# Hybrid attention layer with top-4 mixture of experts and gated tail

A Trainium2 kernel in raw Bass, and a series of changes to it. Each change is traced through the code, then its result is given.

The kernel runs one layer over 512 tokens: a mixing stage, routing of each token to 4 of 32 experts, and a gated, normalized tail. Five engine programs inside one `nc.Block()` are ordered by semaphores alone. For each expert block the sync engine streams weights into `w1q` and `w2h`, the scalar engine (`split_hi`) and the vector engine (`split_lo`) split 16 weight pieces into a ring of four `WS` slots, and the tensor engine multiplies them quarter by quarter into PSUM. The gpsimd engine builds the constants, gathers each block's rows from `f_rows` into `XG`, and at the end gathers expert rows from `y_rows` into `yg`. The tail then adds the gathered rows into `H`, transposes each tile, multiplies by `wpg`, and normalizes into `OUTB` for the store.

## The inputs

The reference program's inputs, by name, type and shape:

~~~text
x: float32 [1, 512, 1024]
p: float32 [1, 1, 512, 256]
g_mix: float32 [1, 1024]
w_in: float32 [1, 1024, 3088]
w_gla_gate: float32 [1, 16, 256]
b_gla_gate: float32 [1, 256]
g_gla_norm: float32 [1, 128]
w_out: float32 [1, 1024, 1024]
g_ffn: float32 [1, 1024]
w_router: float32 [1, 1024, 32]
b_router: float32 [1, 32]
w1: float32 [1, 32, 1024, 2048]
b1: float32 [1, 32, 2048]
w2: float32 [1, 32, 1024, 1024]
b2: float32 [1, 32, 1024]
w_ple_gate: float32 [1, 1024, 1024]
w_ple_proj: float32 [1, 256, 1024]
g_ple: float32 [1, 1024]
g_final: float32 [1024]
~~~

## The kernel

This version passes the check below. Parts that the changes do not touch are left out, as marked.

~~~python
from contextlib import ExitStack
import concourse.bass as bass
from concourse import mybir
F32 = mybir.dt.float32
I32 = mybir.dt.int32
U32 = mybir.dt.uint32
U8 = mybir.dt.uint8
F32R = mybir.dt.float32r
ALU = mybir.AluOpType
ACT = mybir.ActivationFunctionType
AX = mybir.AxisListType
P = 128
SEQ = 512
D = 1024
NT = SEQ // P
NC = D // P
HD = 64
MH = 8
GH = 4
GC = 64
RANK = 16
TAU = 16.0
NE = 32
TOPK = 4
CAP = 96
NEXTRA = SEQ * TOPK // CAP
NBLK = NE + NEXTRA
NTAB = NBLK + 1
MAXFULL = (SEQ - 1) // CAP
LIMIT = 7.0
ALPHA = 1.702
EPS = 1e-6
MASKED = -1.0e30
WU = 6
PIECES = 16
RING = 4
SWI = 8
PLE = 256
def hybrid_layer(nc, x, p, g_mix, w_in, w_gla_gate, b_gla_gate, g_gla_norm, w_out, g_ffn, w_router, b_router,
                 w1, b1, w2, b2, w_ple_gate, w_ple_proj, g_ple, g_final, out):
    ctx = ExitStack()
    with ctx:
        def sb(name, shape, dt=F32):
            return ctx.enter_context(nc.sbuf_tensor(name, shape, dt))
        def sem(name):
            return ctx.enter_context(nc.semaphore(name))
        f_rows = nc.dram_tensor("f_rows", (SEQ, D), F32, kind="Internal").ap()
        y_rows = nc.dram_tensor("y_rows", (NBLK * CAP, D), F32, kind="Internal").ap()
        ple_rows = nc.dram_tensor("ple_rows", (SEQ, D), F32, kind="Internal").ap()
        W = sb("W", [P, 24576])
        w1q = W[:, 0:16384].rearrange("p (q c n) -> p q c n", q=4, c=NC)
        w2h = W[:, 16384:24576].rearrange("p (f n) -> p f n", f=NC)
        def in_w(at, *shape):
            n = 1
            for s in shape:
                n *= s
            v = W[:, at:at + n]
            return v.rearrange("p (a b) -> p a b", a=shape[0]) if len(shape) == 2 else v
# ... lines 59 to 69 left out
        G = in_w(20480, 2, SEQ)
# ... lines 71 to 77 left out
        H = sb("H", [P, NT, D])
# ... lines 79 to 97 left out
        L = sb("L", [P, NT, NE])
# ... lines 99 to 117 left out
        def scope(*shapes):
            with ExitStack() as held_here:
                return [held_here.enter_context(nc.sbuf_tensor(name, shape, dt)) for name, shape, dt in shapes]
# ... lines 121 to 126 left out
        AT, OMS = AT[:], OMS[:]
# ... lines 128 to 136 left out
        ON = M[:, 3072:3584]
        st = M[:, 3584:5632].rearrange("p (c h n) -> p c h n", c=8, h=2)
        F = M[:, 5632:6656]
# ... lines 140 to 153 left out
        HIDT = M2[:, 0:768].rearrange("p (f j) -> p f j", f=NC)
        T1, T2, SIG = M2[0:CAP, 768:1024], M2[0:CAP, 1024:1280], M2[0:CAP, 1280:1536]
        HIDr = M2[0:CAP, 1536:2560]
        YR = M2[0:CAP, 2560:3584]
        XTf = M2[:, 3584:4352].rearrange("p (c j) -> p c j", c=NC)
        XG = M2[0:CAP, 4352:5376]
        TL, wpg = scope(("TL", [P, 10080], F32), ("wpg", [P, 2, NC, 512], F32))
        SG = TL[:, 0:2048].rearrange("p (b n) -> p b n", b=2)
        OUTB = TL[:, 2048:4096].rearrange("p (b n) -> p b n", b=2)
        ps = ctx.enter_context(nc.psum_tensor("ps", [P, 8, 512], F32))
# ... lines 164 to 250 left out
        xh_ready = sem("xh_ready")
        xl_ready = sem("xl_ready")
        bb_hi = sem("bb_hi")
        bb_ready = sem("bb_ready")
# ... lines 255 to 258 left out
        piece_used = sem("piece_used")
        w2_used = sem("w2_used")
        h1_done = sem("h1_done")
        moe_step = sem("moe_step")
        glu_min = sem("glu_min")
        sig_done = sem("sig_done")
        hid_ready = sem("hid_ready")
        th_done = sem("th_done")
        ht_out = sem("ht_out")
        y_done = sem("y_done")
        yr_out = sem("yr_out")
        y_stored = sem("y_stored")
        yg_in = [sem(f"yg_in{t}") for t in range(NT)]
        tail_in = sem("tail_in")
        h2_ready = sem("h2_ready")
        h2t_done = sem("h2t_done")
        h2t_out = sem("h2t_out")
        gm_done = sem("gm_done")
        gm_sig = sem("gm_sig")
        h3_ready = sem("h3_ready")
        h3_ss = sem("h3_ss")
        h3_ms = sem("h3_ms")
        h3_rs = sem("h3_rs")
        o_ready = sem("o_ready")
        o_stored = [sem("o_stored0"), sem("o_stored1")]
        CH = [("qk_g", 1536), ("v_g", 2048), ("q", 0), ("k", 512), ("v", 1024), ("r", 2560)]
        w_in_v = w_in[0].rearrange("(c p) n -> p c n", p=P)
        GRP_AG = 8
        GRP_GATE = 9
        GRP = {"qk_g": 11, "v_g": 15, "q": 19, "k": 23, "ktok": 27, "v": 29, "r": 33}
        NGRP = 37
        slope = [2.0 ** (-8.0 * (h + 1) / MH) for h in range(MH)]
        dbase = [0, 128, 384, 768]
        def load_expert(sp, b, e, guard):
            for u in range(WU):
                if u < 4:
                    if guard:
                        sp.wait_ge(w_lo, b * PIECES + (4 * (u + 1) - PIECES))
                    src = w1[0, bass.ds(e, 1), :, u * 512:(u + 1) * 512].rearrange("o (c p) n -> p (o c) n", p=P)
                    sp.dma_start(w1q[:, u], src).then_inc(w_in_s[u], 16)
                else:
                    k = u - 4
                    if guard:
                        sp.wait_ge(w2_used, b * 2 + (k - 1))
                    src = w2[0, bass.ds(e, 1), k * 512:(k + 1) * 512, :].rearrange("o (c p) n -> p (o c) n", p=P)
                    sp.dma_start(w2h[:, 4 * k:4 * k + 4], src).then_inc(w_in_s[u], 16)
        def extra_blocks(eng, body):
            n = eng.value_load(tab[0:1, NEXTRA:NEXTRA + 1], min_val=0, max_val=NEXTRA)
            with eng.If(n > 0):
                with eng.Fori(0, n) as i:
                    body(i)
            return n
        block = ctx.enter_context(nc.Block())
        @block.sync
        def _(sp):
            for t in range(NT):
                sp.dma_start(H[:, t], x[0, t * P:(t + 1) * P, :]).then_inc(x_in[t], 16)
            sp.dma_start(vraw[0:8, :], g_mix[0].rearrange("(c p) -> c p", p=P)).then_inc(vec_in, 16)
            sp.dma_start(vraw[8:16, :], g_ffn[0].rearrange("(c p) -> c p", p=P)).then_inc(vec_in, 16)
            sp.dma_start(vraw[16:18, :], b_gla_gate[0].rearrange("(c p) -> c p", p=P)).then_inc(vec_in, 16)
            sp.dma_start(vraw[18:19, :], g_gla_norm).then_inc(vec_in, 16)
            sp.dma_start(wag[:], w_in_v[:, :, 3072:3088]).then_inc(vec_in, 16)
            for i in range(2):
                sp.dma_start(wst[:, i], w_in_v[:, :, CH[i][1]:CH[i][1] + 512]).then_inc(wst_in[i], 16)
            for i in range(2, 6):
                sp.wait_ge(proj, GRP[CH[i - 2][0]] + 4)
                sp.dma_start(wst[:, i % 2], w_in_v[:, :, CH[i][1]:CH[i][1] + 512]).then_inc(wst_in[i % 2], 16)
            sp.wait_ge(zero_ready, 1)
            sp.dma_start(y_rows[NE * CAP:, :].rearrange("(i r) n -> r i n", r=CAP), zero.unsqueeze(1).to_broadcast([CAP, NEXTRA, D])).then_inc(y_zeroed, 16)
            wo_v = w_out[0].rearrange("(c p) n -> p c n", p=P)
            for n in range(2):
                sp.wait_ge(proj, GRP[CH[4 + n][0]] + 4)
                sp.dma_start(wst[:, n], wo_v[:, :, n * 512:(n + 1) * 512]).then_inc(wst_in[n], 16)
            sp.wait_ge(tg_done, NT)
            sp.wait_ge(on_ready, NT)
            load_expert(sp, 0, 0, False)
            sp.wait_ge(ple_ready, NT)
            for t in range(NT):
                sp.dma_start(ple_rows[t * P:(t + 1) * P, :], pleo[:, t]).then_inc(ple_stored, 16)
            with sp.Fori(1, NE) as b:
                load_expert(sp, b, b, True)
            sp.wait_ge(tab_ready, 1)
            def body(i):
                e = sp.value_load(tab[0:1, bass.ds(i, 1)], min_val=0, max_val=NE - 1)
                load_expert(sp, i + NE, e, True)
            n = extra_blocks(sp, body)
            sp.wait_ge(piece_used, (n + NE) * PIECES)
            wg_v = w_ple_gate[0].rearrange("(c p) n -> p c n", p=P)
            for i in range(2):
                sp.dma_start(wpg[:, i], wg_v[:, :, i * 512:(i + 1) * 512]).then_inc(wst_in[i], 16)
            sp.wait_ge(w2_used, (n + NE) * 2)
            sp.dma_start(ple_in, ple_rows.rearrange("(t p) n -> p t n", p=P)).then_inc(tail_in, 16)
            sp.dma_start(gfin, g_final.partition_broadcast(P)).then_inc(tail_in, 16)
            for t in range(NT):
                sp.wait_ge(o_ready, t + 1)
                sp.dma_start(out[0, t * P:(t + 1) * P, :], OUTB[:, t % 2]).then_inc(o_stored[t % 2], 16)
            for i in range(2):
                sp.wait_ge(o_stored[i], 16 * (NT // 2))
        @block.gpsimd
        def _(pool):
            made = [0]
            def link(ins):
                made[0] += 1
                ins.then_inc(pool_step, 1)
                pool.wait_ge(pool_step, made[0])
            consts_made = [0]
            def const(ins):
                consts_made[0] += 1
                ins.then_inc(consts, 1)
                pool.wait_ge(consts, consts_made[0])
            pool.dma_start(wgate[:], w_gla_gate[0]).then_inc(small_in, 16)
            pool.dma_start(wr[:], w_router[0].rearrange("(c p) n -> p c n", p=P)).then_inc(small_in, 16)
            pool.dma_start(brow[:], b_router).then_inc(small_in, 16)
            link(pool.memset(ident[:], 0.0))
            const(pool.affine_select(out=ident[:], in_=ident[:], compare_op=ALU.not_equal, fill=1.0, base=0,
                               pattern=[[-1, P]], channel_multiplier=1))
            const(pool.memset(mhalf[:], -0.5))
            pool.wait_ge(x_rstd, 1)
            pool.tensor_tensor(rstd[:, 0:NT], ss[:, 0:NT], mhalf[:, 0:NT], ALU.pow).then_inc(rstd_ready, 1)
            pool.wait_ge(rstd_ready, 1)
            link(pool.memset(ones[:], 1.0))
            const(pool.affine_select(out=before[:], in_=ones[:], compare_op=ALU.is_gt, fill=0.0, base=0,
                               pattern=[[1, P]], channel_multiplier=-1))
            link(pool.memset(keep, 1.0))
            const(pool.memset(keep[:, 0:SEQ:GC], 0.0))
            link(pool.iota(dist[:, 0:512], [[0, GH], [1, P]], base=1, channel_multiplier=-1, allow_small_or_imprecise_dtypes=True))
            link(pool.tensor_scalar(dist[:, 0:512], dist[:, 0:512], 0.0, None, ALU.max))
            link(pool.tensor_scalar(dist[:, 0:512], dist[:, 0:512], 1.0, None, ALU.min))
            for h in range(GH):
                link(pool.memset(dist[0:GC, h * P + GC:(h + 1) * P], 0.0))
            link(pool.tensor_copy(chunk_ok[:], dist[:, 0:512].rearrange("p (h q) -> p h q", h=GH)))
            for t in range(NT):
                n = (t + 1) * P
                dt_ = dist[:, dbase[t]:dbase[t] + n]
                link(pool.iota(dt_, [[1, n]], base=-t * P, channel_multiplier=-1, allow_small_or_imprecise_dtypes=True))
                const(pool.affine_select(out=dt_, in_=dt_, compare_op=ALU.is_ge, fill=MASKED * 256.0, base=t * P,
                                   pattern=[[-1, n]], channel_multiplier=1))
            const(pool.iota(it_j[:], [[1, CAP]], base=0, channel_multiplier=0, allow_small_or_imprecise_dtypes=True))
            const(pool.iota(it_b[:], [[1, NTAB]], base=0, channel_multiplier=0, allow_small_or_imprecise_dtypes=True))
            const(pool.iota(tok[:], [[P, NT]], base=0, channel_multiplier=1, allow_small_or_imprecise_dtypes=True))
            for h in range(GH):
                lo = 64 * (1 - h % 2)
                const(pool.memset(qz[lo:lo + 64, h, :], 0.0))
            const(pool.memset(st[:, 0], 0.0))
            const(pool.memset(AT, 0.0))
            pool.memset(zero, 0.0).then_inc(zero_ready, 1)
            def go_rstd(t):
                pool.wait_ge(go_ss, t + 1)
                pool.tensor_tensor(rsg[:], ssg[:], mhalf[:, 0:GH], ALU.pow).then_inc(go_rs, 1)
            def h_rstd(t):
                pool.wait_ge(h_ms, t + 1)
                pool.tensor_tensor(rstd[:, 4:5], ss[:, 4:5], mhalf[:, 0:1], ALU.pow).then_inc(h_rs, 1)
            for t in range(NT):
                if t > 0:
# ... lines 413 to 418 left out
            for t in range(NT):
                pool.wait_ge(pp_ss, t + 1)
                link(pool.tensor_scalar(ss[:, 5:6], ss[:, 7:8], 1.0 / D, EPS, ALU.mult, ALU.add))
                pool.tensor_tensor(rstd[:, 5:6], ss[:, 5:6], mhalf[:, 0:1], ALU.pow).then_inc(pp_rs, 1)
                pool.wait_ge(pp_out, t + 1)
                if t == 0:
                    pool.wait_ge(gple_in, 16)
                pool.tensor_tensor(pleo[:, t], pleo[:, t], gple, ALU.mult).then_inc(ple_ready, 1)
            def gather(b):
                if b > 0:
                    pool.wait_ge(xt_done, b)
                pool.indirect_dma_start(XG, None, f_rows, bass.IndirectOffsetOnAxis(ap=tokix[:, b:b + 1].bitcast(U32), axis=0)).then_inc(xg_in, 16)
            pool.wait_ge(tab_ready, 1)
            for b in range(NE + 1):
                gather(b)
            n = pool.value_load(tab[0:1, NEXTRA:NEXTRA + 1], min_val=0, max_val=NEXTRA)
            for i in range(NEXTRA):
                with pool.If(n > i):
                    gather(NE + 1 + i)
            pool.wait_ge(blocks_done, 1)
            for t in range(NT):
                for k in range(TOPK):
                    s = t * TOPK + k
                    pool.indirect_dma_start(yg[:, s], None, y_rows, bass.IndirectOffsetOnAxis(ap=sloti[:, s:s + 1].bitcast(U32), axis=0)).then_inc(yg_in[t], 16)
            for t in range(NT):
                pool.wait_ge(h3_ms, t + 1)
                pool.tensor_tensor(rstd[:, 6:7], ss[:, 6:7], mhalf[:, 0:1], ALU.pow).then_inc(h3_rs, 1)
        @block.scalar
        def _(act):
            for t in range(NT):
                act.wait_ge(x_in[t], 16)
                act.activation(xs[:, t], H[:, t], ACT.Square, accum_out=ss[:, t:t + 1]).then_inc(ms_ready, 1)
            act.wait_ge(turned_out, 1)
            for g in range(NC):
                act.wait_ge(proj, g + 1)
                act.activation(aT[:, g], ps[:, g % 4], ACT.Copy, scale=vc[:, g:g + 1]).then_inc(proj_out, 1)
            def evac(g, dst, scale=1.0):
                act.wait_ge(proj, g + 1)
                act.activation(dst, ps[0:dst.shape[0], g % 4], ACT.Copy, scale=scale).then_inc(proj_out, 1)
# ... lines 458 to 496 left out
            def expo(u):
                act.wait_ge(m_ready, u + 1)
                n = (u // MH + 1) * P
                act.activation(Pm[:, u % 4, 0:n], Pm[:, u % 4, 0:n], ACT.Exp, bias=nmax[:, u:u + 1],
                               accum_out=rsum[:, u:u + 1]).then_inc(p_exp, 1)
            def pt_copy(u):
                act.wait_ge(pt_done, u + 1)
                if u >= 2:
                    act.wait_ge(pv_done, u - 1)
                n = (u // MH + 1) * P
                act.activation(PTs[:, u % 2, 0:n], ps[:, 6 + u % 2, 0:n], ACT.Copy).then_inc(pt_out, 1)
            def h_square(t):
                act.wait_ge(h_ready, 2 * t + 2)
                if t == 0:
                    act.wait_ge(y_zeroed, 16)
                else:
                    act.wait_ge(f_stored, 16 * t)
                    act.wait_ge(ft_done, 2 * t)
                act.activation(F, H[:, t], ACT.Square, accum_out=ss[:, 4:5]).then_inc(h_ss, 1)
            def store_f(t):
                act.wait_ge(f_ready, t + 1)
                act.dma_start(f_rows[t * P:(t + 1) * P, :], F).then_inc(f_stored, 16)
# ... lines 519 to 550 left out
            for t in range(NT):
                a = 2 * (t % 2)
                pl = ps[:, a:a + 2].rearrange("p a n -> p (a n)")
                act.wait_ge(pp_done, t + 1)
                act.activation(pleo[:, t], pl, ACT.Square, accum_out=ss[:, 7:8]).then_inc(pp_ss, 1)
                act.wait_ge(pp_rs, t + 1)
                act.activation(pleo[:, t], pl, ACT.Copy, scale=rstd[:, 5:6]).then_inc(pp_out, 1)
            act.wait_ge(bias_in, 64)
            act.activation(BB[:], b12raw, ACT.Copy).then_inc(bb_hi, 1)
            def split_hi(b, p, first=False):
                q, k = p // RING, p % RING
                if k == 0:
                    act.wait_ge(w_in_s[q], b * 16 + 16)
                if not first:
                    act.wait_ge(piece_used, b * PIECES + (p + 1 - RING))
                act.activation(WS[:, k, 0], w1q[:, q, 2 * k:2 * k + 2], ACT.Copy).then_inc(w_hi, 1)
            def split_x(b):
                act.wait_ge(xt_ready, b * 2 + 2)
                act.activation(XTh[:], XTf, ACT.Copy).then_inc(xh_ready, 1)
            def sigmoid(b, q, first):
                act.wait_ge(glu_min, b * 4 + (q + 1))
                if q > 0 or not first:
                    act.wait_ge(hid_ready, b * 4 + q)
                act.activation(SIG, T1, ACT.Sigmoid, scale=ALPHA).then_inc(sig_done, 1)
            def hidden_out(b, g, first):
                act.wait_ge(th_done, b * 2 + (g + 1))
                if not first:
                    act.wait_ge(w2_used, b * 2 + (g - 1))
                act.activation(HIDT[:, 4 * g:4 * g + 4], ps[:, 6 + g, 0:4 * CAP].rearrange("p (f j) -> p f j", f=4),
                               ACT.Copy).then_inc(ht_out, 1)
            def store_y(b, first=False):
                act.wait_ge(y_done, b + 1)
                if not first:
                    act.wait_ge(y_stored, b * 16)
                for i in range(2):
                    act.activation(YR[:, i * 512:(i + 1) * 512], ps[0:CAP, 4 + i], ACT.Copy).then_inc(yr_out, 1)
                act.wait_ge(yr_out, b * 2 + 2)
                act.dma_start(y_rows[bass.ds(b * CAP, CAP), :], YR).then_inc(y_stored, 16)
            def expert_block(b, first=False, second=False):
                if not first:
                    for p in range(0, 4):
                        split_hi(b, p)
                    store_y(b - 1, second)
                for p in range(4, 9):
                    split_hi(b, p)
                sigmoid(b, 0, first)
                for p in range(9, 13):
                    split_hi(b, p)
                sigmoid(b, 1, first)
                for p in range(13, 16):
                    split_hi(b, p)
                sigmoid(b, 2, first)
                hidden_out(b, 0, first)
                sigmoid(b, 3, first)
                act.wait_ge(h1_done, b * 4 + 4)
                split_x(b + 1)
                hidden_out(b, 1, first)
            act.wait_ge(ple_stored, 16 * NT)
            for k in range(RING):
                split_hi(0, k, True)
            split_x(0)
            expert_block(0, True)
            expert_block(1, False, True)
            with act.Fori(2, NE) as b:
                expert_block(b)
            n = extra_blocks(act, lambda i: expert_block(i + NE))
            store_y(n + (NE - 1))
            act.wait_ge(y_stored, (n + NE) * 16)
            act.activation(held[:], tok[0:1, 0:1], ACT.Copy).then_inc(blocks_done, 1)
            def tail_norm(t):
                act.wait_ge(h3_ready, t + 1)
                if t >= 2:
                    act.wait_ge(o_stored[t % 2], 16 * (t // 2))
                act.activation(OUTB[:, t % 2], H[:, t], ACT.Square, accum_out=ssg[:, t:t + 1]).then_inc(h3_ss, 1)
            for t in range(NT):
                for i in range(2):
                    act.wait_ge(h2t_done, 2 * t + i + 1)
                    act.activation(actT[:, 4 * i:4 * i + 4, t * P:(t + 1) * P], ps[:, i].rearrange("p (c q) -> p c q", c=4),
                                   ACT.Copy).then_inc(h2t_out, 1)
                if t >= 1:
                    tail_norm(t - 1)
                act.wait_ge(gm_done, t + 1)
                if t >= 2:
                    act.wait_ge(h3_ready, t - 1)
                a = 2 + 2 * (t % 2)
                act.activation(SG[:, t % 2], ps[:, a:a + 2].rearrange("p a n -> p (a n)"), ACT.Sigmoid).then_inc(gm_sig, 1)
            tail_norm(NT - 1)
        @block.tensor
        def _(pe):
            pe.wait_ge(consts, 1)
            pe.wait_ge(vec_in, 80)
            pe.transpose(ps[:, 7, 0:19], vraw, ident[0:19, 0:19]).then_inc(turned, 1)
            for c in range(NC):
                if c >= 4:
# ... lines 645 to 650 left out
            def group(g, dst, pairs, inc=proj):
                pe.wait_ge(proj_out, g - 3)
                for i, (l, r) in enumerate(pairs):
                    last = pe.matmul(dst, l, r, start=(i == 0), stop=(i == len(pairs) - 1))
                last.then_inc(inc, 1)
# ... lines 656 to 689 left out
            def mix_out(t, n, c):
                if c == 0:
                    pe.wait_ge(wst_in[n], 64)
                    pe.wait_ge(tm_out, t + 1)
                    pe.wait_ge(tg_out, t + 1)
                    if t >= 1 and n == 0:
                        pe.wait_ge(lg_out, t)
                    if 2 * t + n >= 1:
                        pe.wait_ge(h_ready, 2 * t + n)
                last = pe.matmul(ps[:, 3], actT[:, c, t * P:(t + 1) * P], wst[:, n, c], start=(c == 0), stop=(c == NC - 1))
                if c == NC - 1:
                    last.then_inc(wo_done, 1)
# ... lines 702 to 716 left out
            pe.wait_ge(gla_kq, 6)
            pe.wait_ge(consts, 17)
            for t in range(NT):
                tt = slice(t * P, (t + 1) * P)
# ... lines 721 to 796 left out
            def ple_tile(t):
                a = 2 * (t % 2)
                if t >= 2:
                    pe.wait_ge(pp_out, t - 1)
                for n in range(2):
                    for c in range(2):
                        last = pe.matmul(ps[:, a + n], pT[:, c, t * P:(t + 1) * P], wpp[:, c, n * 512:(n + 1) * 512],
                                         start=(c == 0), stop=(c == 1))
                last.then_inc(pp_done, 1)
            for t in range(NT):
                ple_tile(t)
            pe.wait_ge(oh_ready, 1)
            for a in range(NT * TOPK):
                last = pe.matmul(ps[0:CAP, 4, 0:NTAB], ohJ[:, a, :], ohB[:, a, :], start=(a == 0), stop=(a == NT * TOPK - 1))
            last.then_inc(tok_done, 1)
            def turn_x(b):
                pe.wait_ge(xg_in, b * 16 + 16)
                for c in range(NC):
                    last = pe.transpose(ps[:, 6 + c // 4, (c % 4) * CAP:(c % 4 + 1) * CAP], XG[:, c * P:(c + 1) * P], ident[0:CAP, 0:CAP])
                last.then_inc(xt_done, 1)
            def hidden_quarter(b, q, first):
                for k in range(RING):
                    pe.wait_ge(w_lo, b * PIECES + (RING * q + k + 1))
                    if k == 0 and q == 0:
                        pe.wait_ge(xl_ready, b + 1)
                    if k == 0 and not first:
                        pe.wait_ge(hid_ready, b * 4 + (q - 3))
                    for cc in range(2):
# ... lines 825 to 834 left out
            def turn_hidden(b, g):
                pe.wait_ge(hid_ready, b * 4 + (2 * g + 2))
                for f in range(4 * g, 4 * g + 4):
                    last = pe.transpose(ps[:, 6 + g, (f % 4) * CAP:(f % 4 + 1) * CAP], HIDr[:, f * P:(f + 1) * P], ident[0:CAP, 0:CAP])
                last.then_inc(th_done, 1)
            def expert_block(b, first):
                hidden_quarter(b, 0, first)
                turn_x(b + 1)
                hidden_quarter(b, 1, first)
                hidden_quarter(b, 2, first)
                pe.wait_ge(xt_ready, b * 2 + 4)
                turn_hidden(b, 0)
                hidden_quarter(b, 3, first)
                if not first:
                    pe.wait_ge(yr_out, b * 2)
                for f in range(NC):
                    if f == 3:
                        turn_hidden(b, 1)
                    if f % 4 == 0:
                        pe.wait_ge(w_in_s[4 + f // 4], b * 16 + 16)
                        pe.wait_ge(ht_out, b * 2 + (f // 4 + 1))
                    for n in range(2):
                        last = pe.matmul(ps[0:CAP, 4 + n], HIDT[:, f], w2h[:, f, n * 512:(n + 1) * 512], start=(f == 0), stop=False)
                    if f % 4 == 3:
                        last.then_inc(w2_used, 1)
                for n in range(2):
                    last = pe.matmul(ps[0:CAP, 4 + n], sel[:], BB[:, 2 * D + n * 512:2 * D + (n + 1) * 512], start=False, stop=True)
                last.then_inc(y_done, 1)
            pe.wait_ge(pp_out, NT)
            turn_x(0)
            expert_block(0, True)
            with pe.Fori(1, NE) as b:
                expert_block(b, False)
            extra_blocks(pe, lambda i: expert_block(i + NE, False))
            pe.wait_ge(wst_in[0], 80)
            pe.wait_ge(wst_in[1], 80)
            for t in range(NT):
                pe.wait_ge(h2_ready, t + 1)
                for i in range(2):
                    if t >= 1:
                        pe.wait_ge(h2t_out, 2 * t - 1 + i)
                    for c in range(4):
                        last = pe.transpose(ps[:, i, c * P:(c + 1) * P], H[:, t, (4 * i + c) * P:(4 * i + c + 1) * P], ident[:])
                    last.then_inc(h2t_done, 1)
                pe.wait_ge(h2t_out, 2 * t + 2)
                if t >= 2:
                    pe.wait_ge(gm_sig, t - 1)
                for n in range(2):
                    for c in range(NC):
                        last = pe.matmul(ps[:, 2 + 2 * (t % 2) + n], actT[:, c, t * P:(t + 1) * P], wpg[:, n, c],
                                         start=(c == 0), stop=(c == NC - 1))
                last.then_inc(gm_done, 1)
        @block.vector
        def _(dve):
            made = [0]
            def link(ins):
                made[0] += 1
                ins.then_inc(dve_step, 1)
                dve.wait_ge(dve_step, made[0])
            def mean(i, src):
                return dve.tensor_scalar(ss[:, i:i + 1], src, 1.0 / D, EPS, ALU.mult, ALU.add)
            dve.wait_ge(turned, 1)
            dve.tensor_copy(vc[:], ps[:, 7, 0:19]).then_inc(turned_out, 1)
            dve.wait_ge(ms_ready, NT)
            dve.tensor_scalar(ss[:, 0:NT], ss[:, 0:NT], 1.0 / D, EPS, ALU.mult, ALU.add).then_inc(x_rstd, 1)
            dve.wait_ge(rstd_ready, 1)
            for t in range(NT):
                dve.tensor_scalar(xs[:, t], H[:, t], rstd[:, t:t + 1], None, ALU.mult).then_inc(xs_ready, 1)
            dve.wait_ge(consts, 1)
            dve.tensor_tensor(pair[:], ident[0:2 * NE, 0:NE], ident[0:2 * NE, NE:2 * NE], ALU.add).then_inc(pair_ready, 1)
            dve.wait_ge(gx_ready, 1)
            link(dve.tensor_scalar(G, G, 0.0, None, ALU.min))
            dve.wait_ge(gln, 1)
            link(dve.tensor_tensor(G, G, tmpG, ALU.subtract))
            dve.wait_ge(consts, 4)
            for hp in range(2):
                dve.tensor_tensor_scan(G[:, hp], keep, G[:, hp], 0.0, ALU.mult, ALU.add).then_inc(g_ready, 1)
# ... lines 912 to 925 left out
            for hp in range(2):
                dve.tensor_tensor(ktail[:, hp], ktail[:, hp], kraw[:, hp], ALU.mult).then_inc(kt_ready, 1)
            dve.wait_ge(consts, 16)
            dve.wait_ge(kv_done, 7)
            for c in range(7):
# ... lines 931 to 940 left out
            def add_mix(t, n):
                dve.wait_ge(wo_done, 2 * t + n + 1)
                dve.tensor_tensor(H[:, t, n * 512:(n + 1) * 512], H[:, t, n * 512:(n + 1) * 512], ps[:, 3], ALU.add).then_inc(h_ready, 1)
            def ffn_rows(t):
                dve.wait_ge(h_ss, t + 1)
                mean(4, ss[:, 4:5]).then_inc(h_ms, 1)
                dve.wait_ge(h_rs, t + 1)
                dve.tensor_scalar(F, H[:, t], rstd[:, 4:5], None, ALU.mult).then_inc(f_ready, 1)
            def ffn_turned(t):
                for i in range(2):
                    dve.wait_ge(ft_done, 2 * t + i + 1)
                    dve.tensor_tensor(actT[:, 4 * i:4 * i + 4, t * P:(t + 1) * P], ps[:, i].rearrange("p (c q) -> p c q", c=4),
                                      vc[:, 8 + 4 * i:12 + 4 * i].unsqueeze(2).to_broadcast([P, 4, P]), ALU.mult).then_inc(ft_out, 1)
                dve.wait_ge(lg_done, t + 1)
                dve.tensor_copy(L[:, t], ps[:, 3, 0:NE]).then_inc(lg_out, 1)
                dve.wait_ge(lg_out, t + 1)
                link(dve.max(top8[:, t], L[:, t]))
                link(dve.max_index(idx8[:, t], top8[:, t], L[:, t]))
            dve.wait_ge(consts, 17)
            for t in range(NT):
                n = (t + 1) * P
# ... lines 962 to 1000 left out
            A = NT * TOPK
            link(dve.tensor_copy(idxf[:], idx8[:, :, 0:TOPK]))
            link(dve.tensor_tensor(oh, it_b[:, 0:NE].unsqueeze(1).to_broadcast([P, A, NE]),
                                   idxf[:].rearrange("p t k -> p (t k)").unsqueeze(2).to_broadcast([P, A, NE]), ALU.is_equal))
            dve.tensor_reduce(Mk[:], oh.rearrange("p (t k) e -> p t e k", k=TOPK), AX.X, ALU.add).then_inc(mk_ready, 1)
            dve.tensor_tensor(ex4[:], top8[:, :, 0:TOPK], top8[:, :, 0:1].to_broadcast([P, NT, TOPK]), ALU.subtract).then_inc(e_in, 1)
            dve.wait_ge(e_out, 1)
            link(dve.tensor_reduce(s4[:], ex4[:], AX.X, ALU.add))
# ... lines 1009 to 1011 left out
            link(dve.tensor_copy(cnt[:], ps[:, 7, NT * NE:(NT + 1) * NE]))
            link(dve.tensor_scalar(extra[:], cnt[:], CAP + 0.5, None, ALU.is_gt))
            for j in range(2, MAXFULL + 1):
                link(dve.scalar_tensor_tensor(out=extra[:], in0=cnt[:], scalar=j * CAP + 0.5, in1=extra[:], op0=ALU.is_gt, op1=ALU.add))
# ... lines 1016 to 1019 left out
            link(dve.tensor_copy(Jm, rank))
            link(dve.tensor_scalar(full, Jm, CAP - 0.5, None, ALU.is_gt))
            link(dve.tensor_copy(has, full))
            for j in range(2, MAXFULL + 1):
                link(dve.scalar_tensor_tensor(out=full, in0=Jm, scalar=j * CAP - 0.5, in1=full, op0=ALU.is_gt, op1=ALU.add))
            link(dve.scalar_tensor_tensor(out=Jm, in0=full, scalar=-float(CAP), in1=Jm, op0=ALU.mult, op1=ALU.add))
            link(dve.tensor_scalar(xbase[:], xbase[:], float(NE - 1), None, ALU.add))
            link(dve.tensor_tensor(has, has, xbase[:].unsqueeze(1).to_broadcast([P, NT, NE]), ALU.mult))
            link(dve.tensor_tensor(has, has, full, ALU.add))
            link(dve.tensor_tensor(has, has, it_b[:, 0:NE].unsqueeze(1).to_broadcast([P, NT, NE]), ALU.add))
            for src, dst in ((has, Bs), (Jm, Js)):
                for t in range(NT):
                    pr = dve.tensor_tensor(prod[:, t * TOPK:(t + 1) * TOPK], oh[:, t * TOPK:(t + 1) * TOPK],
                                           src[:, t:t + 1].to_broadcast([P, TOPK, NE]), ALU.mult)
                link(pr)
                link(dve.tensor_reduce(dst[:], prod, AX.X, ALU.add))
            link(dve.tensor_tensor(ohB, it_b[:].unsqueeze(1).to_broadcast([P, A, NTAB]), Bs[:].unsqueeze(2).to_broadcast([P, A, NTAB]), ALU.is_equal))
            for t in range(NT):
                tt = ohB[:, t * TOPK:(t + 1) * TOPK]
                link(dve.tensor_scalar(tt, tt, tok[:, t:t + 1], None, ALU.mult))
            dve.tensor_tensor(ohJ, it_j[:].unsqueeze(1).to_broadcast([P, A, CAP]), Js[:].unsqueeze(2).to_broadcast([P, A, CAP]),
                              ALU.is_equal).then_inc(oh_ready, 1)
            link(dve.scalar_tensor_tensor(out=slotf[:], in0=Bs[:], scalar=float(CAP), in1=Js[:], op0=ALU.mult, op1=ALU.add))
            link(dve.tensor_copy(sloti[:], slotf[:]))
            link(dve.tensor_tensor(xcmp, it_b[0:1, 0:NEXTRA].unsqueeze(2).to_broadcast([1, NEXTRA, NE]),
                                   xend[0:1, :].unsqueeze(1).to_broadcast([1, NEXTRA, NE]), ALU.is_ge))
            link(dve.tensor_reduce(tabf[:, 0:NEXTRA], xcmp, AX.X, ALU.add))
            link(dve.tensor_scalar(tabf[:, 0:NEXTRA], tabf[:, 0:NEXTRA], float(NE - 1), None, ALU.min))
            link(dve.tensor_copy(tabf[:, NEXTRA:NEXTRA + 1], xend[0:1, NE - 1:NE]))
            link(dve.tensor_copy(tab[:], tabf[:]))
            dve.wait_ge(tok_done, 1)
            dve.tensor_copy(tokix[:], ps[0:CAP, 4, 0:NTAB]).then_inc(tab_ready, 1)
            def turned_x(b):
                dve.wait_ge(xt_done, b + 1)
                for i in range(2):
                    dve.tensor_tensor(XTf[:, 4 * i:4 * i + 4], ps[:, 6 + i, 0:4 * CAP].rearrange("p (c j) -> p c j", c=4),
                                      vc[:, 8 + 4 * i:12 + 4 * i].unsqueeze(2).to_broadcast([P, 4, CAP]), ALU.mult).then_inc(xt_ready, 1)
            def rest_x(b):
                dve.wait_ge(xt_ready, b * 2 + 2)
                dve.wait_ge(xh_ready, b + 1)
                dve.tensor_tensor(XTl[:], XTf, XTh[:].bitcast(F32), ALU.subtract).then_inc(xl_ready, 1)
            def split_lo(b, p):
                q, k = p // RING, p % RING
                dve.wait_ge(w_hi, b * PIECES + (p + 1))
                dve.tensor_tensor(WS[:, k, 1], w1q[:, q, 2 * k:2 * k + 2], WS[:, k, 0].bitcast(F32), ALU.subtract).then_inc(w_lo, 1)
            def choose_bias(e):
                dve.tensor_tensor(sel[:], pair[:, bass.ds(e, 1)].to_broadcast([2 * NE, CAP]), ones[0:2 * NE, 0:CAP], ALU.mult).then_inc(sel_ready, 1)
            def swiglu(b, q, first):
                s0 = 2 * q
                dve.wait_ge(h1_done, b * 4 + (q + 1))
                if q > 0 or not first:
                    dve.wait_ge(hid_ready, b * 4 + q)
                dve.tensor_scalar(T1, ps[0:CAP, q, 0:512:2], LIMIT, None, ALU.min).then_inc(glu_min, 1)
                dve.tensor_scalar(T2, ps[0:CAP, q, 1:512:2], LIMIT, -LIMIT, ALU.min, ALU.max).then_inc(moe_step, 1)
                dve.wait_ge(moe_step, b * SWI + (s0 + 1))
                dve.wait_ge(glu_min, b * 4 + (q + 1))
                dve.scalar_tensor_tensor(out=T2, in0=T2, scalar=1.0, in1=T1, op0=ALU.add, op1=ALU.mult).then_inc(moe_step, 1)
                dve.wait_ge(moe_step, b * SWI + (s0 + 2))
                dve.wait_ge(sig_done, b * 4 + (q + 1))
                if not first:
                    dve.wait_ge(th_done, b * 2 + (q // 2 - 1))
                dve.tensor_tensor(HIDr[:, q * 256:(q + 1) * 256], T2, SIG, ALU.mult).then_inc(hid_ready, 1)
            def expert_block(b, e, first=False):
                if not first:
                    for p in range(0, 4):
                        split_lo(b, p)
                    dve.wait_ge(y_done, b)
                    choose_bias(e)
                for p in range(4, 8):
                    split_lo(b, p)
                dve.wait_ge(xl_ready, b + 1)
                turned_x(b + 1)
                split_lo(b, 8)
                swiglu(b, 0, first)
                for p in range(9, 13):
                    split_lo(b, p)
                swiglu(b, 1, first)
                for p in range(13, 16):
                    split_lo(b, p)
                swiglu(b, 2, first)
                swiglu(b, 3, first)
                rest_x(b + 1)
            dve.wait_ge(bb_hi, 1)
            dve.tensor_tensor(BB[NE:2 * NE, :], b12raw[NE:2 * NE, :], BB[NE:2 * NE, :].bitcast(F32), ALU.subtract).then_inc(bb_ready, 1)
            for k in range(RING):
                split_lo(0, k)
            dve.wait_ge(pair_ready, 1)
            choose_bias(0)
            turned_x(0)
            rest_x(0)
            expert_block(0, 0, True)
            with dve.Fori(1, NE) as b:
                expert_block(b, b)
            def body(i):
                e = dve.value_load(tab[0:1, bass.ds(i, 1)], min_val=0, max_val=NE - 1)
                expert_block(i + NE, e)
            extra_blocks(dve, body)
            def tail(t):
                dve.wait_ge(gm_sig, t + 1)
                if t == 0:
                    dve.wait_ge(tail_in, 32)
                link(dve.tensor_tensor(SG[:, t % 2], SG[:, t % 2], ple_in[:, t], ALU.mult))
                dve.tensor_tensor(H[:, t], H[:, t], SG[:, t % 2], ALU.add).then_inc(h3_ready, 1)
            def last_norm(t):
                dve.wait_ge(h3_ss, t + 1)
                mean(6, ssg[:, t:t + 1]).then_inc(h3_ms, 1)
                dve.wait_ge(h3_rs, t + 1)
                dve.scalar_tensor_tensor(out=OUTB[:, t % 2], in0=H[:, t], scalar=rstd[:, 6:7], in1=gfin, op0=ALU.mult,
                                         op1=ALU.mult).then_inc(o_ready, 1)
            for t in range(NT + 1):
                if t < NT:
                    dve.wait_ge(yg_in[t], 16 * TOPK)
                    for k in range(TOPK):
                        ins = dve.scalar_tensor_tensor(out=H[:, t], in0=yg[:, t * TOPK + k], scalar=gate[:, t, k:k + 1], in1=H[:, t],
                                                       op0=ALU.mult, op1=ALU.add)
                        if k < TOPK - 1:
                            link(ins)
                        else:
                            ins.then_inc(h2_ready, 1)
                if t >= 1:
                    tail(t - 1)
                    last_norm(t - 1)
_INS = ['x', 'p', 'g_mix', 'w_in', 'w_gla_gate', 'b_gla_gate', 'g_gla_norm', 'w_out', 'g_ffn', 'w_router', 'b_router',
        'w1', 'b1', 'w2', 'b2', 'w_ple_gate', 'w_ple_proj', 'g_ple', 'g_final']
_OUTS = [((1, 512, 1024), 'float32')]
def kernel(**inputs):
# ... lines 1146 to 1151 left out
    for name in _INS:
        a = _np.ascontiguousarray(inputs[name])
        arrays[f"in_{name}_dram"] = a
        args.append(nc.dram_tensor(f"in_{name}_dram", a.shape, _mybir.dt.from_np(a.dtype), kind="ExternalInput").ap())
    for i, (shape, dtype) in enumerate(_OUTS):
        dt = _mybir.dt.from_np(_np.dtype(dtype))
        args.append(nc.dram_tensor(f"out_{i}_dram", shape, dt, kind="ExternalOutput").ap())
# ... lines 1159 to 1162 left out
~~~

## The check

Each version is built for the chip and then run in the instruction-level simulator with its race detector on. The run must end, and the outputs must be finite and agree with the reference within bounds. A version can fail by a data race (a PSUM bank conflict among them), a semaphore race, a deadlock, NaN or inf, wrong values, a read of memory that it has not written, or a refusal by the build. The simulator fills memory that was never written with NaN and refuses most reads of bytes that still belong to an earlier tile.

## Change 1, to the kernel above

~~~diff
--- before.py
+++ after.py
@@ -373,9 +373,6 @@
             const(pool.affine_select(out=ident[:], in_=ident[:], compare_op=ALU.not_equal, fill=1.0, base=0,
                                pattern=[[-1, P]], channel_multiplier=1))
             const(pool.memset(mhalf[:], -0.5))
-            pool.wait_ge(x_rstd, 1)
-            pool.tensor_tensor(rstd[:, 0:NT], ss[:, 0:NT], mhalf[:, 0:NT], ALU.pow).then_inc(rstd_ready, 1)
-            pool.wait_ge(rstd_ready, 1)
             link(pool.memset(ones[:], 1.0))
             const(pool.affine_select(out=before[:], in_=ones[:], compare_op=ALU.is_gt, fill=0.0, base=0,
                                pattern=[[1, P]], channel_multiplier=-1))
@@ -396,6 +393,9 @@
             const(pool.iota(it_j[:], [[1, CAP]], base=0, channel_multiplier=0, allow_small_or_imprecise_dtypes=True))
             const(pool.iota(it_b[:], [[1, NTAB]], base=0, channel_multiplier=0, allow_small_or_imprecise_dtypes=True))
             const(pool.iota(tok[:], [[P, NT]], base=0, channel_multiplier=1, allow_small_or_imprecise_dtypes=True))
+            pool.wait_ge(consts, 2)
+            pool.wait_ge(x_rstd, 1)
+            pool.tensor_tensor(rstd[:, 0:NT], ss[:, 0:NT], mhalf[:, 0:NT], ALU.pow).then_inc(rstd_ready, 1)
             for h in range(GH):
                 lo = 64 * (1 - h % 2)
                 const(pool.memset(qz[lo:lo + 64, h, :], 0.0))
@@ -591,13 +591,13 @@
                     for p in range(0, 4):
                         split_hi(b, p)
                     store_y(b - 1, second)
-                for p in range(4, 9):
+                for p in range(4, 8):
                     split_hi(b, p)
                 sigmoid(b, 0, first)
-                for p in range(9, 13):
+                for p in range(8, 12):
                     split_hi(b, p)
                 sigmoid(b, 1, first)
-                for p in range(13, 16):
+                for p in range(12, 16):
                     split_hi(b, p)
                 sigmoid(b, 2, first)
                 hidden_out(b, 0, first)
@@ -1085,16 +1085,15 @@
                         split_lo(b, p)
                     dve.wait_ge(y_done, b)
                     choose_bias(e)
+                dve.wait_ge(xl_ready, b + 1)
+                turned_x(b + 1)
                 for p in range(4, 8):
                     split_lo(b, p)
-                dve.wait_ge(xl_ready, b + 1)
-                turned_x(b + 1)
-                split_lo(b, 8)
                 swiglu(b, 0, first)
-                for p in range(9, 13):
+                for p in range(8, 12):
                     split_lo(b, p)
                 swiglu(b, 1, first)
-                for p in range(13, 16):
+                for p in range(12, 16):
                     split_lo(b, p)
                 swiglu(b, 2, first)
                 swiglu(b, 3, first)
~~~

The change moves gpsimd's computation of `rstd[:, 0:NT]` after the `tok` iota, drops its wait on its own result, places `turned_x(b + 1)` before pieces 4 to 7, and regroups `split_hi` and `split_lo` in fours. Two things are to be checked: whether the constants now built before the `x_rstd` wait overwrite nothing still in use, and whether `split_hi`, `split_lo`, `sigmoid` and `swiglu` form no circular wait.

The instructions now ahead of the `x_rstd` wait fill `ones`, `before`, `keep`, `dist`, `chunk_ok`, `it_j`, `it_b` and `tok`. Each is wrapped in `link` or `const`, so each completes before the next, and none names `ss` or `mhalf`, which the delayed `pow` reads. In the regrouped loops `split_hi(b, 8)` waits for `piece_used` at 16b + 5, the use of piece 4, whose `split_lo` precedes `swiglu(b, 0)`. Pieces 12 to 15 need pieces 8 to 11, split before `swiglu(b, 1)`. No circle closes there.

What decides is the line after the moved one. The `pow` writes `rstd[:, 0:NT]` on 128 partitions, so Q7 core 4 serves partitions 64 to 79. The next Pool instruction is `const(pool.memset(qz[lo:lo + 64, h, :], 0.0))` with `h` = 0 and `lo` = 64; core k takes partitions 16k to 16k + 15 of each instruction, counted from that instruction's own first partition, so the memset's first slice, again 64 to 79, falls to core 0.

Nothing on gpsimd waits for `rstd_ready` between the two. The Trainium skill's "GPSIMD Engine Reference" says a core starts the next instruction once its own share is done. Core 0 can write those partitions while core 4 still does. The two instructions write different tensors, but two cores then write in one slice of partitions with nothing to order them: a race.

Verdict: it fails with a data race.

Result: the version failed with a data race.

~~~text
RaceCondition: Serialization hazard (Pool instruction with Q7 core 4 writing SBUF partitions 64-79 then Pool instruction with Q7 core 0 writing SBUF partitions 64-79): the earlier instruction is Pool instruction #35 and engine Pool is only synchronized with Pool instructions through #34 when the current instruction issues; two Q7 cores both reading, or both writing, the same 16 SBUF partitions at the same time can corrupt data and hang the Pool engine (seen on trn2 hardware). Make the Pool engine wait for the earlier instruction's completion before it issues the current one.
Earlier instruction:
I-320 :  PL TensorTensor wait:S[x_rstd]>=1 out=[dt.float32@rstd_set:[[8, 128], [1, 4]]] in=[dt.float32@ss_set:[[8, 128], [1, 4]], dt.float32@mhalf_set:[[8, 128], [1, 4]]] op=AluOpType.pow  update:S[rstd_ready]++1
Current instruction:
[cut]
~~~

## Change 2, to the kernel above

This one passes the check and is taken as given; a later change starts from it.

~~~diff
--- before.py
+++ after.py
@@ -268,7 +268,7 @@
         y_done = sem("y_done")
         yr_out = sem("yr_out")
         y_stored = sem("y_stored")
-        yg_in = [sem(f"yg_in{t}") for t in range(NT)]
+        yg_in = [sem(f"yg_in{s}") for s in range(NT * TOPK)]
         tail_in = sem("tail_in")
         h2_ready = sem("h2_ready")
         h2t_done = sem("h2t_done")
~~~

## Change 3, to the kernel above

~~~diff
--- before.py
+++ after.py
@@ -1085,16 +1085,15 @@
                         split_lo(b, p)
                     dve.wait_ge(y_done, b)
                     choose_bias(e)
+                dve.wait_ge(xl_ready, b + 1)
+                turned_x(b + 1)
                 for p in range(4, 8):
                     split_lo(b, p)
-                dve.wait_ge(xl_ready, b + 1)
-                turned_x(b + 1)
-                split_lo(b, 8)
                 swiglu(b, 0, first)
-                for p in range(9, 13):
+                for p in range(8, 12):
                     split_lo(b, p)
                 swiglu(b, 1, first)
-                for p in range(13, 16):
+                for p in range(12, 16):
                     split_lo(b, p)
                 swiglu(b, 2, first)
                 swiglu(b, 3, first)
~~~

The change makes the vector engine run `turned_x(b + 1)` before pieces 4 to 7 and regroups its later `split_lo` calls in fours, while the scalar engine keeps its order. Two things are to be checked: whether `turn_x(b + 1)` can signal `xt_done` without any `split_lo` of pieces 4 to 7, and whether `split_hi(b, 8)`, still ahead of `sigmoid(b, 0)`, gets its `piece_used` count without `swiglu(b, 0)` finishing.

The tensor engine issues `hidden_quarter(b, 0, first)` and then `turn_x(b + 1)`. The quarter waits for `w_lo` at 16b + 1 to 16b + 4, and pieces 0 to 3 are split ahead of the moved lines. Its `xl_ready` count b + 1 comes from `rest_x(b)`, issued before block b begins. `turn_x(b + 1)` waits for `xg_in`, and `gather(b + 1)` waits for `xt_done` at b + 1, from `turn_x(b)`. So `xt_done` reaches b + 2 with pieces 4 to 7 unsplit.

`split_hi(b, 8)` waits for `piece_used` at 16b + 5, the use of piece 4. That use stands at the head of quarter 1, behind `w_lo` at 16b + 5, which `split_lo(b, 4)` posts before `swiglu(b, 0)`. Quarter 1's `hid_ready` count, 4b - 2, belongs to the preceding block.

`sigmoid(b, 0)` therefore follows, and `swiglu(b, 0)` gets its `sig_done`. One quarter on, `split_hi(b, 12)` needs 16b + 9, hence `split_lo(b, 8)`, which stands after `swiglu(b, 0)` but before `swiglu(b, 1)`. None of these waits depends on work that stands behind it. The moved lines take `dve.wait_ge(xl_ready, b + 1)` with them, so `XTf` is still rewritten after `rest_x(b)`, and through its `xh_ready` wait `split_x(b)`, have read it.

Verdict: it passes the check.

Result: the version passed the check.

## Change 4, on top of change 2

~~~diff
--- before.py
+++ after.py
@@ -439,7 +439,7 @@
             for t in range(NT):
                 for k in range(TOPK):
                     s = t * TOPK + k
-                    pool.indirect_dma_start(yg[:, s], None, y_rows, bass.IndirectOffsetOnAxis(ap=sloti[:, s:s + 1].bitcast(U32), axis=0)).then_inc(yg_in[t], 16)
+                    pool.indirect_dma_start(yg[:, s], None, y_rows, bass.IndirectOffsetOnAxis(ap=sloti[:, s:s + 1].bitcast(U32), axis=0)).then_inc(yg_in[s], 16)
             for t in range(NT):
                 pool.wait_ge(h3_ms, t + 1)
                 pool.tensor_tensor(rstd[:, 6:7], ss[:, 6:7], mhalf[:, 0:1], ALU.pow).then_inc(h3_rs, 1)
@@ -622,13 +622,17 @@
                 if t >= 2:
                     act.wait_ge(o_stored[t % 2], 16 * (t // 2))
                 act.activation(OUTB[:, t % 2], H[:, t], ACT.Square, accum_out=ssg[:, t:t + 1]).then_inc(h3_ss, 1)
-            for t in range(NT):
+            def h2_turned(t):
                 for i in range(2):
                     act.wait_ge(h2t_done, 2 * t + i + 1)
                     act.activation(actT[:, 4 * i:4 * i + 4, t * P:(t + 1) * P], ps[:, i].rearrange("p (c q) -> p c q", c=4),
                                    ACT.Copy).then_inc(h2t_out, 1)
+            h2_turned(0)
+            for t in range(NT):
                 if t >= 1:
                     tail_norm(t - 1)
+                if t < NT - 1:
+                    h2_turned(t + 1)
                 act.wait_ge(gm_done, t + 1)
                 if t >= 2:
                     act.wait_ge(h3_ready, t - 1)
@@ -868,7 +872,7 @@
             extra_blocks(pe, lambda i: expert_block(i + NE, False))
             pe.wait_ge(wst_in[0], 80)
             pe.wait_ge(wst_in[1], 80)
-            for t in range(NT):
+            def turn_h2(t):
                 pe.wait_ge(h2_ready, t + 1)
                 for i in range(2):
                     if t >= 1:
@@ -876,6 +880,8 @@
                     for c in range(4):
                         last = pe.transpose(ps[:, i, c * P:(c + 1) * P], H[:, t, (4 * i + c) * P:(4 * i + c + 1) * P], ident[:])
                     last.then_inc(h2t_done, 1)
+            turn_h2(0)
+            for t in range(NT):
                 pe.wait_ge(h2t_out, 2 * t + 2)
                 if t >= 2:
                     pe.wait_ge(gm_sig, t - 1)
@@ -883,6 +889,8 @@
                     for c in range(NC):
                         last = pe.matmul(ps[:, 2 + 2 * (t % 2) + n], actT[:, c, t * P:(t + 1) * P], wpg[:, n, c],
                                          start=(c == 0), stop=(c == NC - 1))
+                    if n == 0 and t < NT - 1:
+                        turn_h2(t + 1)
                 last.then_inc(gm_done, 1)
         @block.vector
         def _(dve):
@@ -1128,8 +1136,8 @@
                                          op1=ALU.mult).then_inc(o_ready, 1)
             for t in range(NT + 1):
                 if t < NT:
-                    dve.wait_ge(yg_in[t], 16 * TOPK)
                     for k in range(TOPK):
+                        dve.wait_ge(yg_in[t * TOPK + k], 16)
                         ins = dve.scalar_tensor_tensor(out=H[:, t], in0=yg[:, t * TOPK + k], scalar=gate[:, t, k:k + 1], in1=H[:, t],
                                                        op0=ALU.mult, op1=ALU.add)
                         if k < TOPK - 1:
~~~

The change gives each gather into `yg` its own semaphore, waited on per addition, and moves each later tile's transposes and evacuation ahead of the previous tile's `gm_done`. Two things are to be checked: whether `turn_h2(t + 1)` gets `h2_ready` without anything that follows `gm_done` of tile `t`, and whether `ps[:, 0]` and `ps[:, 1]` are rewritten only after `h2_turned(t)` has read them.

`h2_ready` reaches t + 2 at the last of tile t + 1's four additions. In the vector loop these follow `tail(t - 1)` and `last_norm(t - 1)` and precede `tail(t)`. `tail(t - 1)` waits for `gm_sig` at t, the sigmoid of tile t - 1. `last_norm(t - 1)` waits for `h3_ss` from `tail_norm(t - 1)`, which the scalar engine issues ahead of `h2_turned(t + 1)`. Each addition waits for `yg_in[t * TOPK + k]` at 16, and the gather with that `s` adds 16 to `yg_in[s]`. None of these asks for `gm_done` at t + 1, so the tensor engine's stop between its two halves ends.

Evacuation `i` of tile t is increment 2t + i + 1 of `h2t_out`. In `turn_h2(t + 1)` the line `pe.wait_ge(h2t_out, 2 * t - 1 + i)` evaluates to 2t + 1 + i, exactly that evacuation, so bank `i` has been read before it is rewritten.

The matmuls between write banks 2 to 5, and `h2_turned(t + 1)` fills the `actT` columns of tile t + 1, which tile t's matmuls do not read.

Verdict: it passes the check.

Result: the version passed the check.

## Change 5, on top of change 4

~~~diff
--- before.py
+++ after.py
@@ -346,7 +346,7 @@
             wg_v = w_ple_gate[0].rearrange("(c p) n -> p c n", p=P)
             for i in range(2):
                 sp.dma_start(wpg[:, i], wg_v[:, :, i * 512:(i + 1) * 512]).then_inc(wst_in[i], 16)
-            sp.wait_ge(w2_used, (n + NE) * 2)
+            sp.wait_ge(yg_in[TOPK - 1], 16)
             sp.dma_start(ple_in, ple_rows.rearrange("(t p) n -> p t n", p=P)).then_inc(tail_in, 16)
             sp.dma_start(gfin, g_final.partition_broadcast(P)).then_inc(tail_in, 16)
             for t in range(NT):
~~~

The change makes the sync engine wait for `yg_in[TOPK - 1]` to reach 16, instead of the final `w2_used` count, before loading `ple_in` and `gfin`. Two things are to be checked: whether that gather's completion implies that every earlier access to the memory behind `ple_in` and `gfin` has finished, and whether the gather can complete without any transfer the sync engine issues after this wait.

`yg_in[TOPK - 1]` is `yg_in[3]`, posted by the gather with `s` = 3. gpsimd issues it after `pool.wait_ge(blocks_done, 1)`. The scalar engine posts `blocks_done` after `y_stored` reaches (n + NE) * 16, so after the last `store_y`, which waits for `y_done` at n + NE. On the tensor engine that matmul follows both of the block's `w2_used` increments, and the Trainium skill's "TensorE: Matmul & The Clock Gate" says matmuls complete in program order. The old count (n + NE) * 2 is therefore implied. The source `ple_rows` is covered too: the scalar engine passes `act.wait_ge(ple_stored, 16 * NT)` before its first expert block. The old count did not order these loads against any gather into `yg`, so nothing is lost there.

The sync engine issues every `load_expert` and both `wpg` loads before this wait. After it come `ple_in`, `gfin` and the stores of `OUTB`. `tail_in` is waited for in `tail(0)` on the vector engine, and gpsimd has no wait between `blocks_done` and the sixteen gathers. The fourth gather adds 16 on its own, and the sync engine proceeds.

Verdict: it passes the check.

Result: the version passed the check.
